# A change to a kernel

A Trainium2 kernel in raw Bass. Each change is traced through the code before it is run; then its result is given, and at the end why.

## The inputs

From the reference program:

~~~python
D_MODEL = 1024
BATCH = 1
SEQ = 512
DEPTH = 1
N_MIXERS = 2
D_FF = 4 * D_MODEL
EPS = 1e-6
GLA_HEADS = 4
GLA_DK = D_MODEL // 2
GLA_DV = D_MODEL
GLA_HEAD_K = GLA_DK // GLA_HEADS
GLA_HEAD_V = GLA_DV // GLA_HEADS
GLA_GATE_RANK = 16
GLA_GATE_NORM = 16.0
GLA_CHUNK = 64
GLA_IN = 2 * GLA_DK + 2 * GLA_DV + GLA_GATE_RANK
FOX_HEADS = 16
FOX_HEAD_DIM = D_MODEL // FOX_HEADS
FOX_BLOCK = 128
FOX_IN = 3 * D_MODEL + FOX_HEADS + D_MODEL
GDN_HEAD_K = 128
GDN_HEAD_V = 128
GDN_HEADS = D_MODEL // GDN_HEAD_V
GDN_CONV = 4
GDN_CHUNK = 64
GDN_QK_DIM = GDN_HEADS * GDN_HEAD_K
GDN_V_DIM = GDN_HEADS * GDN_HEAD_V
GDN_CONV_DIM = 2 * GDN_QK_DIM + GDN_V_DIM
ATT_HEAD_DIM = 128
ATT_HEADS = D_MODEL // ATT_HEAD_DIM
ATT_KV_HEADS = 2
ATT_Q_DIM = ATT_HEADS * ATT_HEAD_DIM
ATT_KV_DIM = ATT_KV_HEADS * ATT_HEAD_DIM
IDX_HEADS = 8
IDX_DIM = 64
TOPK_MAX = 256
Q_BLOCK = 128
ROPE_THETA = 500000.0
ROPE_FRACTION = 4
D_FF_2 = 4 * D_MODEL
_drawn_inputs = setup_inputs
def setup_inputs(seed=0):
    out = dict(first_inputs(seed))
    for name, value in second_inputs(seed + 1).items():
        if name != "x":
            out[name + "_2"] = value
    return out
def setup_inputs(seed=0):
    import zlib
    import numpy as np
    out = dict(_drawn_inputs(seed))
    spreads = {}
    factors = {'norm_mix_g_2': 3.689,
     'gdn_norm_g_2': 7.784,
     'q_norm_g_2': 8.0,
     'k_norm_g_2': 8.0,
     'norm_mlp_g_2': 11.252}
    for name, (base, spread) in spreads.items():
        noise = np.random.default_rng([zlib.crc32(name.encode()), seed]).standard_normal(out[name].shape)
        drawn = base * np.exp(spread * noise) if base else spread * noise
        out[name] = __import__('jax').numpy.asarray(drawn.astype(out[name].dtype))
    for name, factor in factors.items():
        out[name] = (out[name] * factor).astype(out[name].dtype)
    return out
~~~

## The kernel

This version passes the check below. Parts that the changes do not touch are left out, as marked.

~~~python
from contextlib import ExitStack
import numpy as np
import concourse.bass as bass
from concourse import mybir
F32 = mybir.dt.float32
F32R = mybir.dt.float32r
U32 = mybir.dt.uint32
ALU = mybir.AluOpType
ACT = mybir.ActivationFunctionType
AX = mybir.AxisListType
P = 128
SEQ, D, DFF = 512, 1024, 4096
KT = D // P
TT = SEQ // P
# ... lines 15 to 22 left out
GDN_H = 8
# ... lines 24 to 26 left out
AQ0 = GB0 + GDN_H
AK0 = AQ0 + D
AV0 = AK0 + 256
IQ0 = AV0 + 256
# ... lines 31 to 33 left out
GTB0 = GTA0 + D
CONV = 4
ATT_H, ATT_KV = 8, 2
# ... lines 37 to 40 left out
BIG = 1.0e30
G_MIX0, G_FFN0, G_FINAL, G_MIX1, G_MLP1 = 0, 8, 16, 24, 32
G_BGK, G_ON, G_GDN, G_QN, G_KN = 40, 44, 46, 47, 48
N_GAIN = 49
def host_constants():
# ... lines 46 to 53 left out
    ident = np.eye(P, dtype=np.float32)
# ... lines 55 to 68 left out
    ca, sa, pa = rope(SEQ, 32, P)
# ... lines 70 to 75 left out
def build(nc, t, out, const_square, const_wide, upto=99):
    with ExitStack() as ctx:
# ... lines 78 to 89 left out
        raw = [sb(f"raw{b}", [P, KT, P]) for b in range(2)]
        w_hi = [sb(f"w_hi{b}", [P, KT, P], F32R) for b in range(2)]
        w_lo = [sb(f"w_lo{b}", [P, KT, P], F32R) for b in range(2)]
        h_hi, h_lo = sb("h_hi", [P, KT, SEQ], F32R), sb("h_lo", [P, KT, SEQ], F32R)
        m_hi, m_lo = sb("m_hi", [P, KT, SEQ], F32R), sb("m_lo", [P, KT, SEQ], F32R)
        x = sb("x", [P, KT, SEQ])
        ident = sb("ident", [P, P])
        masks = sb("masks", [P, LEVELS + 2, P])
        swap_a, swap_i = sb("swap_a", [P, P]), sb("swap_i", [P, P])
# ... lines 99 to 101 left out
        eps = sb("eps", [P, 1])
        arena = sb("arena", [P, 22400])
        at = [0]
        def take(*shape):
            n = int(np.prod(shape))
            v = arena[:, at[0]:at[0] + n]
            at[0] += n
            assert at[0] <= 22400, at[0]
            if len(shape) == 2:
                v = v.rearrange("p (a b) -> p a b", a=shape[0])
            if len(shape) == 3:
                v = v.rearrange("p (a b c) -> p a b c", a=shape[0], b=shape[1])
            return v
        bank = [ctx.enter_context(nc.psum_tensor(f"bank{i}", [P, SEQ], F32)) for i in range(8)]
        g_bank, b = bank[0:2], bank[2:8]
# ... lines 117 to 120 left out
        sems("piece_in w_hi_ready w_ready phase_done x_in params_in consts_in out_done")
        raw_in = [sem(f"raw_in{i}") for i in range(2)]
        mm_done = [sem(f"mm_done{i}") for i in range(2)]
        bank_free = [sem(f"bank_free{i}") for i in range(2)]
        pieces_sent = [0]
        class Panel:
            def __init__(self, base, per, h, u):
                self.par = (base + u) % 2
                self.n = base + u + per * h
                self.k = (base + u - self.par) // 2 + (per // 2) * h
                self.key = (base, per, h, u)
            def next(self):
                base, per, h, u = self.key
                return Panel(base, per, h, u + 1)
        def load(sp, q, pieces):
            sp.wait_ge(s["w_ready"], q.n + 1)
            for i, (src, c) in enumerate(pieces):
                if i == len(pieces) - 1:
                    if i:
                        sp.wait_ge(s["piece_in"], 16 * pieces_sent[0])
                    sp.dma_start(raw[q.par][:, :, c:c + src.shape[2]], src).then_inc(raw_in[q.par], 16)
                else:
                    sp.dma_start(raw[q.par][:, :, c:c + src.shape[2]], src).then_inc(s["piece_in"], 16)
                    pieces_sent[0] += 1
        def act_split(act, q):
            act.wait_ge(raw_in[q.par], 16 * (q.k + 1))
            act.wait_ge(mm_done[q.par], q.k + 1)
            act.copy(w_hi[q.par][:], raw[q.par][:]).then_inc(s["w_hi_ready"], 1)
        def dve_split(dve, q):
# ... lines 150 to 155 stand in the diff
            for k in range(KT):
                if ready is not None:
                    pe.wait_ge(ready, count + k + 1)
                pe.matmul(g_bank[q.par][:], w_hi[q.par][:, k], hi[:, k], start=(k == 0), stop=False)
                pe.matmul(g_bank[q.par][:], w_hi[q.par][:, k], lo[:, k], start=False, stop=False)
                last = pe.matmul(g_bank[q.par][:], w_lo[q.par][:, k], hi[:, k], start=False, stop=(k == KT - 1))
            last.then_inc(mm_done[q.par], 1)
        def wait_panel(eng, q):
            eng.wait_ge(mm_done[q.par], q.k + 2)
        N_GK = 0
        N_GLA = 1
        N_WO0 = N_GLA + 6 * GLA_H
# ... lines 168 to 175 stand in the diff
        def rows(w):
            return w.rearrange("(k p) c -> p k c", p=P)
        def fence(eng, p):
            eng.drain().then_inc(s["phase_done"], 1)
            eng.wait_ge(s["phase_done"], 4 * p)
        at[0] = 0
        x_tok = take(TT, D)
        par_rows = take(2, P)
        sems("x_t x_s memsets par_t par_s")
        def sp_start(sp):
            gain_rows = [("l0_norm_mix", G_MIX0, 8), ("l0_norm_ffn", G_FFN0, 8), ("final_norm", G_FINAL, 8),
                         ("norm_mix_g_2", G_MIX1, 8), ("norm_mlp_g_2", G_MLP1, 8), ("l0_b_gk", G_BGK, 4),
                         ("l0_g_onorm", G_ON, 2), ("gdn_norm_g_2", G_GDN, 1), ("q_norm_g_2", G_QN, 1),
# ... lines 189 to 191 left out
            sp.dma_start(ident[:], const_square[:, 0:P]).then_inc(s["x_in"], 16)
            load(sp, Panel(N_GK, 0, 0, 0), [(rows(t["l0_w_in"])[:, :, GLA_G0:GLA_G0 + 16], 0),
# ... lines 194 to 203 left out
            sp.dma_start(swap_a[:], const_square[:, c0 + 8 * P:c0 + 9 * P]).then_inc(s["consts_in"], 16)
            sp.dma_start(swap_i[:], const_square[:, c0 + 9 * P:c0 + 10 * P]).then_inc(s["consts_in"], 16)
        PARAM_DMAS = 11
        def pe_start(pe):
            pe.sem_inc(mm_done[0], 1)
            pe.sem_inc(mm_done[1], 1)
            pe.wait_ge(s["x_in"], 32)
            for k in range(KT):
                if k >= 2:
                    pe.wait_ge(s["x_s"], k - 1)
                for tt in range(TT):
                    last = pe.transpose(b[k % 2][:, tt * P:(tt + 1) * P], x_tok[:, tt, k * P:(k + 1) * P], ident[:])
                last.then_inc(s["x_t"], 1)
            pe.wait_ge(s["params_in"], 16 * PARAM_DMAS)
            pe.transpose(b[2][:, 0:N_GAIN], par_rows[0:N_GAIN, 0, :], ident[0:N_GAIN, 0:N_GAIN]).then_inc(s["par_t"], 1)
            n = CONV * 24
            pe.transpose(b[3][:, 0:n], par_rows[0:n, 1, :], ident[0:n, 0:n]).then_inc(s["par_t"], 1)
        def act_start(act):
            for k in range(KT):
                act.wait_ge(s["x_t"], k + 1)
                act.copy(x[:, k], b[k % 2][:]).then_inc(s["x_s"], 1)
            act.wait_ge(s["par_t"], 1)
            act.copy(gains[:], b[2][:, 0:N_GAIN]).then_inc(s["par_s"], 1)
            act.wait_ge(s["par_t"], 2)
            act.copy(conv_w[:], b[3][:, 0:CONV * 24]).then_inc(s["par_s"], 1)
        def dve_start(dve):
            dve.sem_inc(s["w_ready"], 2)
            dve.sem_inc(bank_free[0], 1)
            dve.sem_inc(bank_free[1], 1)
            dve.memset(ones[:], 1.0).then_inc(s["memsets"], 1)
            dve.memset(eps[:], EPS).then_inc(s["memsets"], 1)
# ... lines 235 to 247 left out
        def act_norm(act, nm, bufs):
            sq, acc, r, hb = bufs
            i = nm.i
            for k in range(KT):
                if k >= 2:
                    act.wait_ge(s["n_acc"], KT * i + k - 1)
                act.activation(sq[:, k % 2], x[:, k], ACT.Square).then_inc(s["n_sq"], 1)
            act.wait_ge(s["n_ss"], i + 1)
            act.activation(r, b[0][:], ACT.Ln, scale=1.0 / D, bias=eps[:]).then_inc(s["n_ln"], 1)
            act.wait_ge(s["n_ln"], i + 1)
            act.activation(r, r, ACT.Exp, scale=-0.5).then_inc(s["n_r"], 1)
            if nm.split:
                for k in range(KT):
                    act.wait_ge(s["n_h"], KT * i + k + 1)
                    act.copy(h_hi[:, k], hb[:, k % 2]).then_inc(s["n_hi"], 1)
        def dve_norm(dve, nm, bufs):
            sq, acc, r, hb = bufs
            i = nm.i
            for k in range(KT):
# ... lines 267 to 269 left out
                else:
                    dve.wait_ge(s["n_acc"], KT * i + k)
                    dve.tensor_tensor(acc, acc, sq[:, k % 2], ALU.add).then_inc(s["n_acc"], 1)
# ... lines 273 to 287 left out
        def dve_norm_lo(dve, nm, hb, k):
            dve.wait_ge(s["n_hi"], KT * nm.j + k + 1)
            dve.tensor_tensor(h_lo[:, k], hb[:, k % 2], h_hi[:, k].bitcast(F32), ALU.subtract).then_inc(s["h_ready"], 1)
# ... lines 291 to 321 left out
        gla_sems = sems("q_in k_in v_in vt_ps vt_sb tg gate_r arg_r ab_r ex_r mlev_r slev at_r eb_r qe_r kd_r kdt_ps kdt_sb "
# ... lines 323 to 346 left out
        def act_gates(act):
# ... lines 348 to 350 left out
            act.copy(gk_low[0:GLA_RANK, :], g_bank[q.par][0:GLA_RANK, :]).then_inc(s["gkl"], 1)
            for h in range(GLA_H):
# ... lines 353 to 355 left out
                act.activation(gt[:, h % 2], b[h % 2][:], ACT.Abs,
                               bias=gains[:, G_BGK + h:G_BGK + h + 1]).then_inc(s["ga"], 1)
                act.wait_ge(s["ga"], h + 1)
                act.activation(gt[:, h % 2], gt[:, h % 2], ACT.Exp, scale=-1.0).then_inc(s["ge"], 1)
                act.wait_ge(s["ge"], h + 1)
                act.activation(gt[:, h % 2], gt[:, h % 2], ACT.Ln, bias=1.0).then_inc(s["gl"], 1)
        def dve_gates(dve):
# ... lines 363 to 365 left out
            dve.sem_inc(bank_free[q.par], 1)
            dve.wait_ge(s["gk_in"], 32)
            for h in range(GLA_H):
                dve.wait_ge(s["ga"], h + 1)
                dve.tensor_scalar(arg[:, h % 2], b[h % 2][:], gains[:, G_BGK + h:G_BGK + h + 1], 0.0,
                                  ALU.add, ALU.min).then_inc(s["gm"], 1)
                dve.wait_ge(s["gm"], h + 1)
                dve.wait_ge(s["gl"], h + 1)
                dve.tensor_tensor(arg[:, h % 2], arg[:, h % 2], gt[:, h % 2], ALU.subtract).then_inc(s["gd"], 1)
                dve.wait_ge(s["gd"], h + 1)
                dve.tensor_tensor_scan(b_all[:, h], keep, arg[:, h % 2], 0.0, ALU.mult, ALU.add).then_inc(s["gscan"], 1)
                dve.wait_ge(s["gscan"], h + 1)
                dve.tensor_scalar(b_all[:, h], b_all[:, h], 1.0 / GLA_GATE_NORM, None, ALU.mult).then_inc(s["gbs"], 1)
            dve.sem_inc(s["gla_done"], 1)
# ... lines 380 to 386 left out
        def pe_part(pe, q, i):
            if i == 0:
                pe.wait_ge(s["w_ready"], q.n + 3)
                pe.wait_ge(bank_free[q.par], q.k + 1)
            for k in (2 * i, 2 * i + 1):
                pe.matmul(g_bank[q.par][:], w_hi[q.par][:, k], h_hi[:, k], start=(k == 0), stop=False)
                pe.matmul(g_bank[q.par][:], w_hi[q.par][:, k], h_lo[:, k], start=False, stop=False)
                last = pe.matmul(g_bank[q.par][:], w_lo[q.par][:, k], h_hi[:, k], start=False, stop=(k == KT - 1))
            if i == 3:
                last.then_inc(mm_done[q.par], 1)
        def pe_gla(pe):
            for u in range(6):
                pe_panel(pe, Panel(N_GLA, 12, 0, u), h_hi, h_lo)
            def body(hp2, e, front):
# ... lines 401 to 406 left out
                pe.wait_ge(s["q_in"], h + 1)
# ... lines 408 to 463 left out
        def act_gla(act):
# ... lines 465 to 497 left out
            def body(hp2, e, front):
                h = 2 * hp2 + e
                yb = head_in[e][:, 2:4]
                def q(u):
                    return Panel(N_GLA, 12, hp2, 6 * (e + 1) + u)
                if front:
                    act_split(act, q(1))
                decay(h, 2)
                for xh in range(2):
                    act.wait_ge(s["vt_ps"], 2 * h + xh + 1)
                    act.copy(v_tok[:, :, xh * P:(xh + 1) * P], tiles(b[4 + xh][:])).then_inc(s["vt_sb"], 1)
                decay(h, 3)
                if front:
                    q_evac(h + 1, e + 1, 0, q(0))
                    act_split(act, q(2))
                decay(h, 4)
                decay(h, 5)
                if front:
                    q_evac(h + 1, e + 1, 1, q(1))
                    act_split(act, q(3))
                decay(h, 6)
                if front:
                    act_split(act, q(4))
                act.wait_ge(s["kdt_ps"], h + 1)
                act.copy(kd_tok, tiles(b[2][:])).then_inc(s["kdt_sb"], 1)
                if front:
                    act_split(act, q(5))
                    q_evac(h + 1, e + 1, 4, q(4))
                    act_split(act, q(6))
                for xh in range(2):
                    act.wait_ge(s["o_ps"], 2 * h + xh + 1)
                    act.activation(osq[:, xh], b[2 + xh][:], ACT.Square).then_inc(s["osq_r"], 1)
                act.wait_ge(s["on_ps"], h + 1)
                act.activation(rb, b[4][:], ACT.Ln, scale=1.0 / GLA_V, bias=eps[:]).then_inc(s["oln"], 1)
                act.wait_ge(s["oln"], h + 2)
                act.activation(rb, rb, ACT.Exp, scale=-0.5).then_inc(s["or_r"], 1)
                if front:
                    decay(h + 1, 0)
                    decay(h + 1, 1)
                    to_start(h + 1)
                    q_evac(h + 1, e + 1, 5, q(5))
                for xh in range(2):
                    act.wait_ge(s["y2"], 2 * h + xh + 1)
                    act.copy(m_hi[:, bass.ds(2 * h + xh, 1)].rearrange("p a t -> p (a t)"), yb[:, xh]).then_inc(s["y_hi"], 1)
            gla_heads(act, body)
        def dve_gla(dve):
            def evac(g, e, u, q):
                dst = head_in[e % 2][:, u]
                if u < 4:
                    wait_panel(dve, q)
                    dve.tensor_copy(dst, g_bank[q.par][:]).then_inc(s["v_in"], 1)
                    dve.wait_ge(s["v_in"], 2 * g + u - 1)
                    dve.sem_inc(bank_free[q.par], 1)
                else:
                    dve.wait_ge(s["tg"], 2 * g + u - 3)
                    dve.scalar_tensor_tensor(dst, dst, 1.0, g_bank[q.par][:], ALU.add, ALU.mult).then_inc(bank_free[q.par], 1)
            def exponent(g, i):
# ... lines 555 to 559 left out
                dve.tensor_tensor(arg[:, i % 2].rearrange("p (c t) -> p c t", t=w), v,
                                  v[:, :, c:c + 1].broadcast_to([P, SEQ // w, w]), ALU.subtract).then_inc(s["arg_r"], 1)
# ... lines 562 to 569 left out
            def body(hp2, e, front):
# ... lines 571 to 593 left out
                for c in range(NCH - 1):
# ... lines 595 to 599 left out
                    else:
                        dve.wait_ge(s["st_r"], (NCH - 1) * h + c)
                        e1 = CHUNK * (c + 1) - 1
                        dve.scalar_tensor_tensor(state[:, c + 1], state[:, c], eb[:, e1:e1 + 1], u,
                                                 ALU.mult, ALU.add).then_inc(s["st_r"], 1)
# ... lines 605 to 608 left out
                dve.tensor_tensor(osq[:, 0], osq[:, 0], osq[:, 1], ALU.add).then_inc(s["osum"], 1)
# ... lines 610 to 627 left out
            dve.sem_inc(s["y1"], 2)
            gla_heads(dve, body)
        def pool_gla(pool):
            with pool.Fori(0, GLA_H // 2) as hp2:
                for e in range(2):
                    h = 2 * hp2 + e
                    qf, kf = head_in[e][:, 0], head_in[e][:, 1]
                    def add(lv):
                        pool.wait_ge(s["sm_r"], LEVELS * h + lv + 1)
                        pool.wait_ge(s["at_r"], NL * h + lv + 1)
                        pool.tensor_tensor(a_t, a_t, tiles(sm[:, lv % 2]), ALU.add).then_inc(s["at_r"], 1)
                    pool.wait_ge(s["q_in"], h + 1)
# ... lines 640 to 672 left out
        def dve_wout(dve, base):
            with dve.Fori(0, KT // 2) as m:
                for u in range(2):
# ... lines 676 to 679 left out
                    dve.tensor_tensor(xm, xm, g_bank[q.par][:], ALU.add).then_inc(bank_free[q.par], 1)
# ... lines 681 to 695 left out
        def act_mlp(act, base, i, bufs, ends):
            rl, sq = bufs
            n = KT * GROUPS * i
            def group(g, no_next):
                for u in range(16):
# ... lines 701 to 703 left out
                    if u < 8:
                        wait_panel(act, q)
                        act.wait_ge(s["hid_ready"], n + KT * g + u + 1)
                        act.activation(rl[:, u % 2], g_bank[q.par][:], ACT.Relu).then_inc(s["rl"], 1)
# ... lines 708 to 710 left out
                        act.copy(m_hi[:, u], sq[:, u % 2]).then_inc(s["hid_hi"], 1)
# ... lines 712 to 715 left out
        def dve_mlp(dve, base, i, bufs, ends):
            rl, sq = bufs
            n = KT * GROUPS * i
            def group(g, no_next):
                for u in range(16):
# ... lines 721 to 723 left out
                    if u < 8:
                        dve.wait_ge(s["rl"], n + KT * g + u + 1)
                        dve.tensor_tensor(sq[:, u % 2], rl[:, u % 2], rl[:, u % 2], ALU.mult).then_inc(s["sqr"], 1)
                        dve.sem_inc(bank_free[q.par], 1)
                        dve.wait_ge(s["sqr"], n + KT * g + u + 1)
                        dve.wait_ge(s["hid_hi"], n + KT * g + u + 1)
                        dve.tensor_tensor(m_lo[:, u], sq[:, u % 2], m_hi[:, u].bitcast(F32),
                                          ALU.subtract).then_inc(s["hid_ready"], 1)
                    else:
                        wait_panel(dve, q)
                        dve.tensor_tensor(x[:, u - 8], x[:, u - 8], g_bank[q.par][:], ALU.add).then_inc(bank_free[q.par], 1)
                dve.sem_inc(s["down_done"], 1)
            with dve.Fori(0, GROUPS - ends) as g:
# ... lines 737 to 741 left out
        def pe_out(pe, y_tok):
            for tt in range(TT):
                for hf in range(2):
# ... lines 745 to 747 left out
                    for k in range(4):
                        last = pe.transpose(b[i % 2][:, k * P:(k + 1) * P], x[:, 4 * hf + k, tt * P:(tt + 1) * P], ident[:])
                    last.then_inc(s["y_ps"], 1)
        def act_out(act, y_tok):
            for i in range(2 * TT):
                act.wait_ge(s["y_ps"], i + 1)
                act.copy(y_tok[:, i // 2, (i % 2) * 512:(i % 2 + 1) * 512], b[i % 2][:]).then_inc(s["y_sb"], 1)
# ... lines 755 to 760 left out
        at[0] = 22400 - (SEQ + TT * 40 + ATT_H * SEQ)
        kept0 = at[0]
        gb = take(SEQ)
        gb_tok = take(TT, 40)
        o_att = take(ATT_H, SEQ)
        at[0] = 0
        ca, sa, ci, si = take(SEQ), take(SEQ), take(SEQ), take(SEQ)
        keep2 = take(SEQ)
        ak = take(2, SEQ)
        v_key = [take(TT, P) for _ in range(ATT_KV)]
        sel = take(1280)
# ... lines 772 to 785 stand in the diff
        n_max, r_sum = take(TT), take(TT)
        hp = take(4)
        small = take(SEQ)
        ik = take(SEQ)
        sc = take(1152)
        av = take(2, SEQ)
        gtmp = take(3, SEQ)
        lg = gtmp[:, 0:2]
        top8 = take(3, 8)
        assert at[0] <= kept0, (at[0], kept0)
        off = [0, 128, 384, 768]
        koff = [0, 512, 896, 1152]
        sems("t_in in1 z_ga z_ge z_gl z_gt z_mx z_sp z_g z_gb z_ea z_b wt_ps wt_sb gbt_ps gbt_sb "
             "r_sq r_ss r_ln r_r r_y rp_ps rp_cc rp_ss rp_out av_ps av_sb lg_ps lg_r lg_a sc_m mx8 rp8 sel_r zsel "
             "aq_in gtb_in s_ps ms_r nm_r nms ex_a rs_r pn_r pt_ps pt_sb pv_ps att_done")
        def sp_in1(sp):
            w = rows(t["w_in_2"][0])
# ... lines 803 to 809 stand in the diff
                    sp.wait_ge(s["phase_done"], 16)
                    for j, dst in enumerate((ca, sa, ci, si, keep2)):
                        sp.dma_start(dst, const_wide[j]).then_inc(s["t_in"], 16)
                    for j, n in enumerate(("dt_bias_2", "a_log_2")):
                        sp.dma_start(hp[0:GDN_H, j:j + 1], t[n].rearrange("a d -> d a")).then_inc(s["t_in"], 16)
        def pe_rms(pe, c, bk):
            pe.wait_ge(s["r_sq"], c + 1)
            pe.matmul(bk[:], ones[:], sq128, start=True, stop=True).then_inc(s["r_ss"], 1)
        def act_rms(act, c, src, bk):
            if isinstance(c, int) and c == 0:
                pass
            else:
                act.wait_ge(s["r_ss"], c)
                act.wait_ge(s["r_y"], c)
            act.activation(sq128, src, ACT.Square).then_inc(s["r_sq"], 1)
            act.wait_ge(s["r_ss"], c + 1)
            act.activation(r128, bk[:], ACT.Ln, scale=1.0 / P, bias=eps[:]).then_inc(s["r_ln"], 1)
            act.wait_ge(s["r_ln"], c + 1)
            act.activation(r128, r128, ACT.Exp, scale=-0.5).then_inc(s["r_r"], 1)
        def dve_rms(dve, c, src, gain):
            dve.wait_ge(s["r_r"], c + 1)
            dve.scalar_tensor_tensor(src, src, gains[:, gain:gain + 1], r128, ALU.mult, ALU.mult).then_inc(s["r_y"], 1)
        def pe_rope(pe, c, src, swap):
            if not (isinstance(c, int) and c == 0):
                pe.wait_ge(s["rp_ss"], c)
            pe.matmul(b[5][:], swap[:], src, start=True, stop=True).then_inc(s["rp_ps"], 1)
        def pool_rope(pool, c, src, cos):
            if not (isinstance(c, int) and c == 0):
                pool.wait_ge(s["rp_out"], c)
            pool.tensor_tensor(rp_c, src, cos, ALU.mult).then_inc(s["rp_cc"], 1)
        def dve_rope(dve, c, src, sin):
            if not (isinstance(c, int) and c == 0):
                dve.wait_ge(s["rp_out"], c)
            dve.wait_ge(s["rp_ps"], c + 1)
            dve.tensor_tensor(rp_s, b[5][:], sin, ALU.mult).then_inc(s["rp_ss"], 1)
            dve.wait_ge(s["rp_cc"], c + 1)
            dve.wait_ge(s["rp_ss"], c + 1)
            dve.tensor_tensor(src, rp_c, rp_s, ALU.add).then_inc(s["rp_out"], 1)
        idx_ropes = [(0, ik)] + [(1 + j, iqs[:, j]) for j in range(4)]
        def pe_in1(pe):
            for u in range(10):
                pe_panel(pe, Panel(N_IN1, 0, 0, u), h_hi, h_lo, s["h_ready"] if u == 0 else None, 2 * KT)
                if u == 1:
                    pe.wait_ge(s["in1"], 1)
                    for tt in range(TT):
                        last = pe.transpose(b[0][:, tt * P:(tt + 1) * P], small[:, tt * P:(tt + 1) * P], ident[:])
# ... lines 856 to 858 left out
            for tt in range(TT):
                last = pe.transpose(b[1][:, tt * 40:(tt + 1) * 40], gb[0:40, tt * P:(tt + 1) * P], ident[0:40, 0:40])
# ... lines 861 to 864 left out
            for c, src in idx_ropes:
                pe_rope(pe, c, src, swap_i)
            for i in range(2):
                pe_rms(pe, i, b[4])
            for i in range(2):
                pe.wait_ge(s["r_y"], i + 1)
                pe_rope(pe, 5 + i, ak[:, i], swap_a)
            for i in range(2):
                pe.wait_ge(s["in1"], 9 + i)
                for tt in range(TT):
                    last = pe.transpose(b[2 + i][:, tt * P:(tt + 1) * P], av[:, i, tt * P:(tt + 1) * P], ident[:])
                last.then_inc(s["av_ps"], 1)
            pe.wait_ge(s["wt_sb"], 1)
            pe.wait_ge(s["rp_out"], 5)
            i = 0
            for q in range(1, TT):
                for hh in range(IDX_H):
                    if i >= 2:
                        pe.wait_ge(s["lg_r"], i - 1)
                    else:
                        pe.wait_ge(s["gbt_sb"], 1)
# ... lines 886 to 892 stand in the diff
                q = Panel(N_IN1, 0, 0, u)
                act_split(act, q.next())
                wait_panel(act, q)
                act.copy(dst[u], g_bank[q.par][:]).then_inc(s["in1"], 1)
                act.wait_ge(s["in1"], u + 1)
                act.sem_inc(bank_free[q.par], 1)
                if u == 1:
                    act.wait_ge(s["wt_ps"], 1)
                    act.mul(w_tok, tiles(b[0][:])[:, :, 64:64 + IDX_H], (IDX_H * IDX_D) ** -0.5).then_inc(s["wt_sb"], 1)
                    act.wait_ge(s["t_in"], 16 * 7)
                    g = gtmp[0:GDN_H, 0]
                    act.activation(g, small[0:GDN_H, :], ACT.Abs, bias=hp[0:GDN_H, 0:1]).then_inc(s["z_ga"], 1)
                    act.activation(hp[0:GDN_H, 2:3], hp[0:GDN_H, 1:2], ACT.Exp).then_inc(s["z_ea"], 1)
                    act.wait_ge(s["z_ga"], 1)
                    act.activation(g, g, ACT.Exp, scale=-1.0).then_inc(s["z_ge"], 1)
                    act.wait_ge(s["z_ge"], 1)
                    act.activation(g, g, ACT.Ln, bias=1.0).then_inc(s["z_gl"], 1)
                    act.wait_ge(s["z_b"], 1)
                    act.activation(gb[32:32 + GDN_H, :], small[32:32 + GDN_H, :], ACT.Tanh, scale=0.5).then_inc(s["z_gt"], 1)
            act.wait_ge(s["gbt_ps"], 1)
            act.copy(gb_tok, b[1][:, 0:TT * 40].rearrange("p (t c) -> p t c", t=TT)).then_inc(s["gbt_sb"], 1)
            for i in range(2):
                act_rms(act, i, ak[:, i], b[4])
# ... lines 916 to 921 stand in the diff
                dve_split(dve, Panel(N_IN1, 0, 0, u).next())
                if u == 1:
                    g, m = gtmp[0:GDN_H, 0], gtmp[0:GDN_H, 1]
                    dve.wait_ge(s["in1"], 1)
                    dve.wait_ge(s["t_in"], 16 * 7)
                    dve.tensor_scalar(m, small[0:GDN_H, :], hp[0:GDN_H, 0:1], 0.0, ALU.add, ALU.max).then_inc(s["z_mx"], 1)
                    dve.wait_ge(s["z_mx"], 1)
                    dve.wait_ge(s["z_gl"], 1)
                    dve.tensor_tensor(m, m, g, ALU.add).then_inc(s["z_sp"], 1)
# ... lines 931 to 935 left out
                    dve.tensor_tensor_scan(gb[0:GDN_H, :], keep2[0:GDN_H, :], m, 0.0, ALU.mult, ALU.add).then_inc(s["z_gb"], 1)
                    dve.wait_ge(s["z_gt"], 1)
                    bt = gb[32:32 + GDN_H, :]
                    dve.tensor_scalar(bt, bt, 1.0, 0.5, ALU.add, ALU.mult).then_inc(s["z_gb"], 1)
                    dve.sem_inc(s["z_b"], 1)
            for c, src in idx_ropes:
                dve_rope(dve, c, src, si)
            for i in range(2):
                dve_rms(dve, i, ak[:, i], G_KN)
            for i in range(2):
                dve_rope(dve, 5 + i, ak[:, i], sa)
# ... lines 947 to 949 left out
            for q in range(1, TT):
                n = P * (q + 1)
                acc = sc[:, sco[q]:sco[q] + n]
                for hh in range(IDX_H):
                    dve.wait_ge(s["lg_ps"], i + 1)
                    w = w_tok[:, q, hh:hh + 1]
                    if hh == 0:
# ... lines 957 to 960 left out
                        dve.sem_inc(s["lg_a"], 1)
                    else:
# ... lines 963 to 966 left out
                        dve.tensor_tensor(acc, acc, lgt, ALU.add).then_inc(s["lg_a"], 1)
                    i += 1
            dve.wait_ge(s["sc_m"], 3)
            with dve.Fori(0, TOPK // 8):
# ... lines 971 to 977 left out
            for q in range(1, TT):
                n = P * (q + 1)
                dve.tensor_scalar(sel[:, off[q]:off[q] + n], sc[:, sco[q]:sco[q] + n], TAKEN, 1.0,
                                  ALU.is_equal, ALU.subtract).then_inc(s["sel_r"], 1)
            dve.wait_ge(s["sel_r"], 3)
            dve.wait_ge(s["zsel"], 2)
        def pool_in1(pool):
            pool.wait_ge(s["t_in"], 16 * 7)
            pool.wait_ge(s["in1"], 6)
            for c, src in idx_ropes:
                pool_rope(pool, c, src, ci)
            for i in range(2):
                pool.wait_ge(s["r_y"], i + 1)
                pool_rope(pool, 5 + i, ak[:, i], ca)
            pool.memset(sel[:, 0:P], 0.0).then_inc(s["zsel"], 1)
            pool.wait_ge(s["zsel"], 1)
            pool.affine_select(out=sel[:, 0:P], in_=sel[:, 0:P], compare_op=ALU.is_ge, fill=-1.0, base=0,
# ... lines 995 to 1095 stand in the diff
        tz = take(2, SEQ)
        zg = take(2, SEQ)
        kbe, q_dec = take(SEQ), take(SEQ)
        pick = take(2, P)
        gc_b, be_b, eg_b = take(SEQ), take(SEQ), take(SEQ)
        sq2 = take(2, SEQ)
        kb = take(SEQ)
        dec = take(TT, P)
        ek = take(SEQ)
        a_tr = take(TT, P)
# ... lines 1106 to 1125 left out
        def sp_gdn(sp):
            w = rows(t["w_in_2"][0])
            with sp.Fori(0, GDN_H // 2) as hp2:
                for e in range(2):
                    for u, c in enumerate((QKV0, QKV0 + 1024, QKV0 + 2048, Z0, GTA0)):
                        load(sp, Panel(N_GDN, 10, hp2, 5 * e + u), [(w[:, :, bass.ds(c + P * e + 2 * P * hp2, P)], 0)])
        def gdn_heads(eng, body):
            with eng.Fori(0, GDN_H // 2 - 1) as hp2:
                body(hp2, 0, True)
                body(hp2, 1, True)
            body(GDN_H // 2 - 1, 0, True)
# ... lines 1137 to 1143 left out
        def pe_gdn(pe):
# ... lines 1145 to 1151 left out
            def body(hp2, e, front):
# ... lines 1153 to 1264 left out
        def act_conv_in(act, g, q, u):
            wait_panel(act, q)
            act.wait_ge(s["ub0"], 3 * g + u + 1)
            act.copy(ub[:, CONV - 1:CONV - 1 + SEQ], g_bank[q.par][:]).then_inc(s["c_in"], 1)
            act.wait_ge(s["c_in"], 3 * g + u + 1)
            act.sem_inc(bank_free[q.par], 1)
        def act_tanh(act, i, par, src):
            if not (isinstance(i, int) and i < 2):
                act.wait_ge(s["tz_d"], i - 1)
            act.activation(tz[:, par], src, ACT.Tanh, scale=0.5).then_inc(s["tz_t"], 1)
        def act_l2(act, g, banks):
            for i in range(2):
                act.wait_ge(s["l_ss"], 2 * g + i + 1)
                act.activation(rr[:, i], banks[i][:], ACT.Ln, scale=0.25, bias=eps[:]).then_inc(s["l_ln"], 1)
            for i in range(2):
                act.wait_ge(s["l_ln"], 2 * g + i + 1)
                act.activation(rr[:, i], rr[:, i], ACT.Exp, scale=-0.5).then_inc(s["l_r"], 1)
        def act_bcast(act, g, i, bk):
            act.wait_ge(s["bc_ps"], 2 * g + i + 1)
            act.copy(gc_b if i == 0 else be_b, bk[:]).then_inc(s["bc_sb"], 1)
        def act_gdn(act):
# ... lines 1286 to 1297 left out
            for i in range(2):
                act.wait_ge(s["c_s"], i + 1)
                act.activation(sq2[:, i], qkv[:, i], ACT.Square).then_inc(s["l_sq"], 1)
# ... lines 1301 to 1303 left out
            act.activation(ek, ek, ACT.Exp, scale=-1.0).then_inc(s["ek_b"], 1)
            act.sem_inc(s["oo_ln"], 1)
            def body(hp2, e, front):
# ... lines 1307 to 1313 left out
                def tok(i):
                    act.wait_ge(s["tok_ps"], 3 * h + i + 1)
                    act.copy((vb_tok, kbe_tok, kdec_tok)[i], tiles(b[(4, 5, 4)[i]][:])).then_inc(s["tok_sb"], 1)
# ... lines 1317 to 1343 left out
                for f in range(2):
                    act.copy(u_m[:, 2 * f:2 * f + 2], tiles(b[2 * f + 1][:])[:, 2 * f:2 * f + 2]).then_inc(s["u_sb"], 1)
                act.copy(w_t, b[4][:]).then_inc(s["u_sb"], 1)
                if front:
                    act_split(act, q(3))
                    act.wait_ge(s["c_s"], 3 * g + 1)
                    act.activation(sq2[:, 0], qkv[:, o], ACT.Square).then_inc(s["l_sq"], 1)
# ... lines 1351 to 1353 left out
                    act.activation(sq2[:, 1], qkv[:, o + 1], ACT.Square).then_inc(s["l_sq"], 1)
# ... lines 1355 to 1365 left out
                act.activation(o_sq, y_m.rearrange("p t c -> p (t c)"), ACT.Square).then_inc(s["oo_sq"], 1)
                if front:
                    act.wait_ge(s["ek_a"], g + 1)
                    act.activation(ek, ek, ACT.Exp, scale=-1.0).then_inc(s["ek_b"], 1)
# ... lines 1370 to 1383 left out
        def dve_gdn(dve):
# ... lines 1385 to 1467 left out
            def body(hp2, e, front):
# ... lines 1469 to 1690 left out
            dve.sem_inc(s["att_done"], 1)
# ... lines 1692 to 1730 left out
~~~

## The check

Each version is built for the chip and then run in the instruction-level simulator with its race detector on. The run must end, and the outputs must be finite and agree with the reference within bounds. A version can fail by a data race, a semaphore race, a deadlock, NaN or inf, wrong values, a read of memory that it has not written, or a refusal by the build. The simulator fills memory that was never written with NaN and refuses most reads of bytes that still belong to an earlier tile.

## Change 1, to the kernel above

~~~diff
--- before.py
+++ after.py
@@ -150,6 +150,11 @@
             dve.wait_ge(s["w_hi_ready"], q.n + 1)
             dve.tensor_tensor(w_lo[q.par][:], raw[q.par][:], w_hi[q.par][:].bitcast(F32),
                               ALU.subtract).then_inc(s["w_ready"], 1)
+        def pool_split(pool, q):
+            pool.wait_ge(s["w_ready"], q.n + 2)
+            pool.wait_ge(s["w_hi_ready"], q.n + 1)
+            pool.tensor_tensor(w_lo[q.par][:], raw[q.par][:], w_hi[q.par][:].bitcast(F32),
+                               ALU.subtract).then_inc(s["w_ready"], 1)
         def pe_panel(pe, q, hi, lo, ready=None, count=0):
             pe.wait_ge(s["w_ready"], q.n + 3)
             pe.wait_ge(bank_free[q.par], q.k + 1)
@@ -168,8 +173,8 @@
         N_FF0 = N_WO0 + KT
         GROUPS = DFF // D
         N_IN1 = N_FF0 + 16 * GROUPS
-        N_ATT = N_IN1 + 10
-        N_GDN = N_ATT + 2 * ATT_H
+        N_ATT = N_IN1 + 10 + ATT_H
+        N_GDN = N_ATT + ATT_H
         N_WO1 = N_GDN + 5 * GDN_H
         N_FF1 = N_WO1 + KT
         N_END = N_FF1 + 16 * GROUPS
@@ -772,14 +777,13 @@
         r0 = at[0]
         ms = take(1280)
         p_t = take(1280)
-        aq = take(SEQ)
+        aq = take(2, SEQ)
         r1, at[0] = at[0], r0
         iqs = take(4, SEQ)
         at[0] = r0
         nb2 = norm_bufs()
         assert at[0] <= r1
         at[0] = r1
-        gtb = take(SEQ)
         rp_c, rp_s = take(SEQ), take(SEQ)
         r128, sq128 = take(SEQ), take(SEQ)
         w_tok = take(TT, IDX_H)
@@ -803,7 +807,7 @@
             first = Panel(N_IN1, 0, 0, 0)
             load(sp, first, [(w[:, :, c:c + 32], d) for c, d in ((GA0, 0), (GB0, 32), (IW0, 64), (GTA0, 96))])
             load(sp, Panel(N_IN1, 0, 0, 1), [(w[:, :, IK0:IK0 + IDX_D], 0), (w[:, :, IK0:IK0 + IDX_D], IDX_D)])
-            cols = [IQ0 + P * i for i in range(4)] + [AK0, AK0 + P, AV0, AV0 + P]
+            cols = [IQ0 + P * i for i in range(4)] + [AK0, AK0 + P, AV0, AV0 + P] + [GTB0 + P * i for i in range(ATT_H)]
             for i, c in enumerate(cols):
                 load(sp, Panel(N_IN1, 0, 0, 2 + i), [(w[:, :, c:c + P], 0)])
                 if i == 0:
@@ -886,7 +890,10 @@
                     r = slice(IDX_D * (hh % 2), IDX_D * (hh % 2) + IDX_D)
                     pe.matmul(b[i % 2][:, 0:P * (q + 1)], iqs[r, hh // 2, q * P:(q + 1) * P], ik[r, 0:P * (q + 1)],
                               start=True, stop=True).then_inc(s["lg_ps"], 1)
+                    pe_part(pe, Panel(N_IN1, 0, 0, 10 + i // 4), i % 4)
                     i += 1
+            for u in range(10 + i // 4, 10 + ATT_H):
+                pe_panel(pe, Panel(N_IN1, 0, 0, u), h_hi, h_lo)
         def act_in1(act):
             dst = [small, ik] + [iqs[:, j] for j in range(4)] + [ak[:, 0], ak[:, 1], av[:, 0], av[:, 1]]
             for u in range(10):
@@ -916,6 +923,13 @@
             for i in range(2):
                 act.wait_ge(s["av_ps"], i + 1)
                 act.copy(v_key[i], tiles(b[2 + i][:])).then_inc(s["av_sb"], 1)
+            for h in range(ATT_H):
+                q = Panel(N_IN1, 0, 0, 10 + h)
+                act_split(act, q.next())
+                wait_panel(act, q)
+                act.activation(o_att[:, h], g_bank[q.par][:], ACT.Tanh, scale=0.5).then_inc(s["gtb_in"], 1)
+                act.wait_ge(s["gtb_in"], h + 1)
+                act.sem_inc(bank_free[q.par], 1)
         def dve_in1(dve):
             dve.memset(gb[0:64, :], 0.0).then_inc(s["z_b"], 1)
             for u in range(10):
@@ -995,101 +1009,129 @@
                                pattern=[[-1, P]], channel_multiplier=1).then_inc(s["zsel"], 1)
             sco = [None, 0, 256, 640]
             for q in range(1, TT):
+                for u in range(3 * q + 8, min(3 * q + 11, 18)):
+                    pool_split(pool, Panel(N_IN1, 0, 0, u))
                 pool.wait_ge(s["lg_a"], IDX_H * q)
                 d = sc[:, sco[q] + P * q:sco[q] + P * (q + 1)]
                 pool.affine_select(out=d, in_=d, compare_op=ALU.is_ge, fill=NOT_CAUSAL, base=0,
                                    pattern=[[-1, P]], channel_multiplier=1).then_inc(s["sc_m"], 1)
+            pool_split(pool, Panel(N_IN1, 0, 0, 18))
         HPK = ATT_H // ATT_KV
+        def att_heads(eng, body):
+            with eng.Fori(0, HPK // 2) as pair:
+                body(pair, 0, 0, True)
+                body(pair, 1, 0, True)
+            for pair in range(HPK // 2, ATT_H // 2):
+                body(pair, 0, 1, True)
+                body(pair, 1, 1, pair < ATT_H // 2 - 1)
         def sp_att(sp):
             w = rows(t["w_in_2"][0])
-            for kv in range(ATT_KV):
-                with sp.Fori(0, HPK) as j:
-                    for u, c in enumerate((AQ0, GTB0)):
-                        load(sp, Panel(N_ATT + 2 * HPK * kv, 2, j, u), [(w[:, :, bass.ds(c + HPK * kv * P + P * j, P)], 0)])
+            with sp.Fori(0, ATT_H // 2) as pair:
+                for e in range(2):
+                    load(sp, Panel(N_ATT, 2, pair, e), [(w[:, :, bass.ds(AQ0 + P * e + 2 * P * pair, P)], 0)])
         def pe_att(pe):
-            for kv in range(ATT_KV):
-                with pe.Fori(0, HPK) as j:
-                    h = j + HPK * kv
-                    for u in range(2):
-                        pe_panel(pe, Panel(N_ATT + 2 * HPK * kv, 2, j, u), h_hi, h_lo)
-                    pe.wait_ge(s["att_done"], h + 1)
-                    pe_rms(pe, h + 2, b[4])
-                    pe.wait_ge(s["r_y"], h + 3)
-                    pe_rope(pe, h + 7, aq, swap_a)
-                    pe.wait_ge(s["rp_out"], h + 8)
-                    for q in range(TT):
-                        pe.matmul(b[q][:, 0:P * (q + 1)], aq[:, q * P:(q + 1) * P], ak[:, kv, 0:P * (q + 1)],
-                                  start=True, stop=True).then_inc(s["s_ps"], 1)
-                    pe.wait_ge(s["pn_r"], TT * h + TT)
-                    for k in range(TT):
-                        for q in range(k, TT):
-                            last = pe.transpose(b[k][:, (q - k) * P:(q - k + 1) * P],
-                                                ms[:, off[q] + k * P:off[q] + (k + 1) * P], ident[:])
-                        last.then_inc(s["pt_ps"], 1)
-                    for k in range(TT):
-                        pe.wait_ge(s["pt_sb"], TT * h + k + 1)
-                        last = pe.matmul(b[4][:, k * P:SEQ], v_key[kv][:, k, :], p_t[:, koff[k]:koff[k] + SEQ - k * P],
-                                         start=(k == 0), stop=(k == TT - 1), skip_group_check=True)
-                    last.then_inc(s["pv_ps"], 1)
+            pe_panel(pe, Panel(N_ATT, 2, 0, 0), h_hi, h_lo)
+            pe_rms(pe, 2, b[5])
+            pe.wait_ge(s["r_y"], 3)
+            pe_rope(pe, 7, aq[:, 0], swap_a)
+            def body(pair, e, kv, front):
+                h = 2 * pair + e
+                pe.wait_ge(s["rp_out"], h + 8)
+                for q in range(TT):
+                    pe.matmul(b[q][:, 0:P * (q + 1)], aq[:, e, q * P:(q + 1) * P], ak[:, kv, 0:P * (q + 1)],
+                              start=True, stop=True).then_inc(s["s_ps"], 1)
+                if front:
+                    for i in range(4):
+                        pe_part(pe, Panel(N_ATT, 2, pair, e + 1), i)
+                    pe_rms(pe, h + 3, b[5])
+                pe.wait_ge(s["pn_r"], TT * h + TT)
+                for k in range(TT):
+                    for q in range(k, TT):
+                        last = pe.transpose(b[k][:, (q - k) * P:(q - k + 1) * P],
+                                            ms[:, off[q] + k * P:off[q] + (k + 1) * P], ident[:])
+                    last.then_inc(s["pt_ps"], 1)
+                if front:
+                    pe.wait_ge(s["r_y"], h + 4)
+                    pe_rope(pe, h + 8, aq[:, 1 - e], swap_a)
+                pe.wait_ge(s["att_done"], h + 1)
+                for k in range(TT):
+                    pe.wait_ge(s["pt_sb"], TT * h + k + 1)
+                    last = pe.matmul(b[4][:, k * P:SEQ], v_key[kv][:, k, :], p_t[:, koff[k]:koff[k] + SEQ - k * P],
+                                     start=(k == 0), stop=(k == TT - 1), skip_group_check=True)
+                last.then_inc(s["pv_ps"], 1)
+            att_heads(pe, body)
         def act_att(act):
-            for kv in range(ATT_KV):
-                with act.Fori(0, HPK) as j:
-                    h = j + HPK * kv
-                    for u in range(2):
-                        q = Panel(N_ATT + 2 * HPK * kv, 2, j, u)
-                        act_split(act, q.next())
-                        wait_panel(act, q)
-                        if u == 0:
-                            act.wait_ge(s["att_done"], h + 1)
-                            act.copy(aq, g_bank[q.par][:]).then_inc(s["aq_in"], 1)
-                            act.wait_ge(s["aq_in"], h + 1)
-                        else:
-                            act.activation(gtb, g_bank[q.par][:], ACT.Tanh, scale=0.5).then_inc(s["gtb_in"], 1)
-                            act.wait_ge(s["gtb_in"], h + 1)
-                        act.sem_inc(bank_free[q.par], 1)
-                    act_rms(act, h + 2, aq, b[4])
-                    for q in range(TT):
-                        act.wait_ge(s["nms"], h + 1)
-                        m = ms[:, off[q]:off[q] + P * (q + 1)]
-                        act.activation(m, m, ACT.Exp, scale=P ** -0.5, bias=n_max[:, q:q + 1],
-                                       accum_out=r_sum[:, q:q + 1]).then_inc(s["ex_a"], 1)
-                    for k in range(TT):
-                        act.wait_ge(s["pt_ps"], TT * h + k + 1)
-                        act.copy(p_t[:, koff[k]:koff[k] + SEQ - k * P], b[k][:, 0:SEQ - k * P]).then_inc(s["pt_sb"], 1)
+            def q_in(g, par, q):
+                act_split(act, q.next())
+                wait_panel(act, q)
+                act.copy(aq[:, par], g_bank[q.par][:]).then_inc(s["aq_in"], 1)
+                act.wait_ge(s["aq_in"], g + 1)
+                act.sem_inc(bank_free[q.par], 1)
+                act.wait_ge(s["r_ss"], g + 2)
+                act.activation(sq128, aq[:, par], ACT.Square).then_inc(s["r_sq"], 1)
+            def rsqrt(g):
+                act.wait_ge(s["r_ss"], g + 3)
+                act.wait_ge(s["r_y"], g + 2)
+                act.activation(r128, b[5][:], ACT.Ln, scale=1.0 / P, bias=eps[:]).then_inc(s["r_ln"], 1)
+                act.wait_ge(s["r_ln"], g + 3)
+                act.activation(r128, r128, ACT.Exp, scale=-0.5).then_inc(s["r_r"], 1)
+            q_in(0, 0, Panel(N_ATT, 2, 0, 0))
+            rsqrt(0)
+            def body(pair, e, kv, front):
+                h = 2 * pair + e
+                if front:
+                    q_in(h + 1, 1 - e, Panel(N_ATT, 2, pair, e + 1))
+                for q in range(TT):
+                    act.wait_ge(s["nms"], h + 1)
+                    m = ms[:, off[q]:off[q] + P * (q + 1)]
+                    act.activation(m, m, ACT.Exp, scale=P ** -0.5, bias=n_max[:, q:q + 1],
+                                   accum_out=r_sum[:, q:q + 1]).then_inc(s["ex_a"], 1)
+                if front:
+                    rsqrt(h + 1)
+                for k in range(TT):
+                    act.wait_ge(s["pt_ps"], TT * h + k + 1)
+                    act.copy(p_t[:, koff[k]:koff[k] + SEQ - k * P], b[k][:, 0:SEQ - k * P]).then_inc(s["pt_sb"], 1)
+            att_heads(act, body)
         def dve_att(dve):
-            for kv in range(ATT_KV):
-                with dve.Fori(0, HPK) as j:
-                    h = j + HPK * kv
-                    for u in range(2):
-                        dve_split(dve, Panel(N_ATT + 2 * HPK * kv, 2, j, u).next())
-                    dve_rms(dve, h + 2, aq, G_QN)
-                    dve_rope(dve, h + 7, aq, sa)
-                    for q in range(TT):
-                        dve.wait_ge(s["s_ps"], TT * h + q + 1)
-                        n = P * (q + 1)
-                        m = ms[:, off[q]:off[q] + n]
-                        dve.scalar_tensor_tensor(m, sel[:, off[q]:off[q] + n], BIG, b[q][:, 0:n],
-                                                 ALU.mult, ALU.add).then_inc(s["ms_r"], 1)
-                    for q in range(TT):
-                        dve.wait_ge(s["ms_r"], TT * h + q + 1)
-                        dve.tensor_reduce(n_max[:, q:q + 1], ms[:, off[q]:off[q] + P * (q + 1)], AX.X, ALU.max,
-                                          negate=True).then_inc(s["nm_r"], 1)
-                    dve.wait_ge(s["nm_r"], TT * h + TT)
-                    dve.tensor_scalar(n_max, n_max, P ** -0.5, None, ALU.mult).then_inc(s["nms"], 1)
-                    dve.wait_ge(s["ex_a"], TT * h + TT)
-                    dve.reciprocal(r_sum, r_sum).then_inc(s["rs_r"], 1)
-                    dve.wait_ge(s["rs_r"], h + 1)
-                    for q in range(TT):
-                        m = ms[:, off[q]:off[q] + P * (q + 1)]
-                        dve.tensor_scalar(m, m, r_sum[:, q:q + 1], None, ALU.mult).then_inc(s["pn_r"], 1)
-                    dve.wait_ge(s["pv_ps"], h + 1)
-                    dve.wait_ge(s["gtb_in"], h + 1)
-                    dve.scalar_tensor_tensor(o_att[:, bass.ds(h, 1)].rearrange("p a t -> p (a t)"), gtb, 1.0, b[4][:],
-                                             ALU.add, ALU.mult).then_inc(s["att_done"], 1)
+            dve.wait_ge(s["w_ready"], N_ATT + 3)
+            dve_split(dve, Panel(N_ATT, 2, 0, 0).next())
+            dve_rms(dve, 2, aq[:, 0], G_QN)
+            dve_rope(dve, 7, aq[:, 0], sa)
+            def body(pair, e, kv, front):
+                h = 2 * pair + e
+                for q in range(TT):
+                    dve.wait_ge(s["s_ps"], TT * h + q + 1)
+                    n = P * (q + 1)
+                    m = ms[:, off[q]:off[q] + n]
+                    dve.scalar_tensor_tensor(m, sel[:, off[q]:off[q] + n], BIG, b[q][:, 0:n],
+                                             ALU.mult, ALU.add).then_inc(s["ms_r"], 1)
+                for q in range(TT):
+                    dve.wait_ge(s["ms_r"], TT * h + q + 1)
+                    dve.tensor_reduce(n_max[:, q:q + 1], ms[:, off[q]:off[q] + P * (q + 1)], AX.X, ALU.max,
+                                      negate=True).then_inc(s["nm_r"], 1)
+                dve.wait_ge(s["nm_r"], TT * h + TT)
+                dve.tensor_scalar(n_max, n_max, P ** -0.5, None, ALU.mult).then_inc(s["nms"], 1)
+                if front:
+                    dve_split(dve, Panel(N_ATT, 2, pair, e + 1).next())
+                dve.wait_ge(s["ex_a"], TT * h + TT)
+                dve.reciprocal(r_sum, r_sum).then_inc(s["rs_r"], 1)
+                dve.wait_ge(s["rs_r"], h + 1)
+                for q in range(TT):
+                    m = ms[:, off[q]:off[q] + P * (q + 1)]
+                    dve.tensor_scalar(m, m, r_sum[:, q:q + 1], None, ALU.mult).then_inc(s["pn_r"], 1)
+                if front:
+                    dve_rms(dve, h + 3, aq[:, 1 - e], G_QN)
+                    dve_rope(dve, h + 8, aq[:, 1 - e], sa)
+                dve.wait_ge(s["pv_ps"], h + 1)
+                o = o_att[:, bass.ds(h, 1)].rearrange("p a t -> p (a t)")
+                dve.scalar_tensor_tensor(o, o, 1.0, b[4][:], ALU.add, ALU.mult).then_inc(s["att_done"], 1)
+            att_heads(dve, body)
         def pool_att(pool):
-            with pool.Fori(0, ATT_H) as h:
-                pool.wait_ge(s["r_y"], h + 3)
-                pool_rope(pool, h + 7, aq, ca)
+            with pool.Fori(0, ATT_H // 2) as pair:
+                for e in range(2):
+                    h = 2 * pair + e
+                    pool.wait_ge(s["r_y"], h + 3)
+                    pool_rope(pool, h + 7, aq[:, e], ca)
         at[0] = 0
         ub = take(SEQ + CONV)
         qkv = take(2 * 3, SEQ)
~~~

### Trace

1. The hunks, in order.
   - `pool_split` is new: Pool writes `w_lo` and increments `w_ready`.
   - `N_ATT` becomes `N_IN1 + 18`, and `N_GDN` becomes `N_ATT + 8`.
   - `aq` gets two slots and the `gtb` buffer goes.
   - `cols` gains eight GTB panels.
   - PE puts `pe_part` calls between the indexer matmuls.
   - ACT writes tanh into `o_att` for panels 10..17.
   - Pool splits panels 11..18.
   - Attention is reordered with a one-head lead. Its RMS moves from `b[4]` to `b[5]`, and the DVE waits on `gtb_in` go.

2. Panel numbering. The old `N_GDN` was `N_IN1 + 10 + 16`, and the new one is `N_IN1 + 18 + 8`, so both are +26 and later phases keep their counts. SP loads 2 + 8 + 8 = 18 panels in in1, then 8 in attention. PE uses panels 0..9 in the first loop. With 24 logits (i = 0..23), `10 + i // 4` covers panels 10..15. The tail `range(16, 18)` covers 16 and 17. Attention covers `N_ATT` + 0, then + h + 1 for h = 0..6. All eight are used once.

3. Does every panel get exactly one split? On ACT, in1 splits 1..10 and the new loop splits 11..18. `q_in(0)` splits `N_ATT+1`, and `q_in(h+1)` splits `N_ATT+h+2`, up to `N_ATT+8 = N_GDN`. On the w_lo side, DVE does 1..10. Pool does q=1: 11,12,13; q=2: 14,15,16; q=3: `range(17, 18)`, so 17; then 18. DVE then does `N_ATT+1` and `N_ATT+h+2`. No gap and no repeat.

4. Can two engines race on `w_ready`? It starts at 2, so split n brings it to n+3. Pool's first wait for u=11 is `q.n + 2` = N_IN1+13, which is DVE's split of panel 10. DVE resumes only after `dve.wait_ge(s["w_ready"], N_ATT + 3)`, which is Pool's split of panel 18. Each handover is a wait, so each value has one producer. Closed.

5. Are Pool's writes of `w_lo` safe? `w_hi_ready` n+1 follows ACT's wait `mm_done >= q.k + 1`, which covers the matmuls of panel n-2. The raw tile is refilled only at `w_ready >= q.n + 1`, after the split of n-2. All operands are SBUF, which Pool may access. Each Q7 core works on its own partitions, so no core reads another's bytes here. The output dtype is F32R. The Trainium skill does not say that a Pool tensor_tensor is barred from it, and whether the unprinted Pool lines already write it is not shown. This stays a small risk.

6. Is there a cycle in in1? At i=0 PE needs panel 10, split by DVE in the u=9 trip. ACT reaches its new loop after `av_ps`, which PE increments before the logits. At h=0 ACT splits 11, needing panel 9, then waits for panel 10, which ends at i=3. At i=4 PE needs panel 11, which Pool splits before its `lg_a` wait. Split 13 needs the panel 11 matmuls, i=7. Pool then waits `lg_a >= 8`, which the printed DVE loop gives without waiting for Pool. Split 14 is needed only at i=16. Split 16 needs panel 14, i=19, then `lg_a` 16; split 17 needs panel 15, i=23. `lg_a` 24 depends on logits whose panels 14 and 15 are already split. Split 18 needs panel 16 from the PE tail. No cycle. The increments of `lg_r` are left out; the printed DVE wait on `lg_ps` places the logit reads on DVE.

7. Does split 18 wait for a load issued only in `sp_att`? It does, but the old DVE split of panel 10 in in1 likewise needed the first load of the old `sp_att`. Its `load` waits only for `w_ready` 19 (relative), the split of panel 16. Closed.

8. `o_att` is written in in1. It lies in the kept block from 17632, above `assert at[0] <= kept0`. ACT writes slot h from panel 10+h, column GTB0 + P*h, the right head. DVE no longer waits on `gtb_in`. However, ACT itself waits `gtb_in >= h + 1` in in1 before all later work, and DVE waits `ex_a` from later ACT Exps before reading `o`. Every slot is therefore ordered. The value (tanh + 1) * `b[4]` is unchanged.

9. Space. `r1 - r0` grows from 1280+1280+512 = 3072 to 3584 floats, and removing `gtb` returns 512. The net is zero. `aq` lies at r0+2560, beyond `iqs` (2048). Its overlap with the norm buffers concerns a norm finished before `aq` is first written in attention.

10. `b[5]` is now shared by RMS and rope. For the first use, `pe_rms(pe, 2, b[5])` must follow DVE's rope 6 read. PE waited on `lg_r` in the logits loop, and DVE had waited `rp_ss >= 7` before those logits. In the body, `pe_rms(h+3)` follows PE's wait `rp_out >= h + 8`. `pe_rope(h+8)` follows `r_y >= h + 4`, which follows `r_r`, which follows ACT's `r_ln` wait, so the Ln read of `b[5]` is over. Ordered both ways.

11. First trip, h=0. PE waits `rp_out` 8 and issues the scores, the panel `N_ATT+1` parts, and RMS 3. The panel needs `w_ready` N_ATT+4, from DVE's opening split. ACT splits `N_ATT+2`, copies `aq[:,1]`, squares it (`r_ss >= 3`, `r_sq` = 4), then does the Exps. DVE gives `nms` = 1, splits `N_ATT+2`, waits `ex_a` 4, and gives `pn_r` 4. ACT's `rsqrt(1)` needs `r_ss` 4, which PE gives before its `pn_r` wait. DVE's RMS needs `r_r` 4. PE transposes, waits `r_y` 4 and ropes with `rp_ps` 9. Pool gives `rp_cc` 9 after `r_y` 4. Only then does DVE wait `pv_ps` 1. PE waits `att_done >= 1`, the same seed value the old body asked for at h=0. No cycle.

12. Middle trip, h=3 (pair=1, e=1): `Panel(N_ATT, 2, 1, 2)` is N_ATT+4 and its next is +5. ACT copies into `aq[:,0]`, last read by head 2's scores. `mm_done` for panel +4 comes from PE instructions issued after those scores, and matmuls complete in program order by the Trainium skill's TensorE page. Pool's read of it ended before `rp_out` 10, awaited by PE. Head 4 uses kv=1 from `pair=2`, as HPK=4 requires. Last trip, h=7: front is False, so nothing is split or roped in it, and Pool's eight ropes match.

13. Remaining reuse.
    - `ms` for h+1 is written after `pv_ps` h+1, past the transposes.
    - `p_t` copies wait on `pt_ps`, issued after the previous PV matmuls.
    - Scores overwrite `b[0..3]` after PV waited on `pt_sb`.
    - `b[4]` is guarded by PE's `att_done` wait.
    - `r128` is guarded by `r_y >= g + 2`, and `sq128` by `r_ss >= g + 2`.
    - `n_max` is rewritten after `ex_a`, and `r_sum` after `nms`, which follows DVE's own `pv_ps` wait and hence `pn_r`.

14. No fault appears in the printed lines. The riskiest new access is the RMS write into `b[5]`, closed by `pe.wait_ge(s["rp_out"], h + 8)` and `pe.wait_ge(s["r_y"], h + 4)`. Next is `w_ready` shared by two engines, closed by the wait for `N_ATT + 3`. What remains is Pool's F32R output and the omitted lines. The forecast is a pass.

Verdict before the run: it passes the check (chance of passing: 84 in 100).

### Result

The version passed the check.

## Why change 1 passed

A near version failed with a semaphore race:

~~~text
SemaphoreRace: DVE (I-8461) increments semaphore 102:w_ready from 118 to 119 and is not ordered after SP (I-10652)'s wait for it >= 118, which can be met by Pool (I-10477) (incremented it to 118) and also by this update: on hardware the wait may pass after either.
~~~

From that version to this one:

~~~diff
--- before.py
+++ after.py
@@ -152,4 +152,5 @@
                               ALU.subtract).then_inc(s["w_ready"], 1)
         def pool_split(pool, q):
+            pool.wait_ge(s["w_ready"], q.n + 2)
             pool.wait_ge(s["w_hi_ready"], q.n + 1)
             pool.tensor_tensor(w_lo[q.par][:], raw[q.par][:], w_hi[q.par][:].bitcast(F32),
@@ -1093,4 +1094,5 @@
             att_heads(act, body)
         def dve_att(dve):
+            dve.wait_ge(s["w_ready"], N_ATT + 3)
             dve_split(dve, Panel(N_ATT, 2, 0, 0).next())
             dve_rms(dve, 2, aq[:, 0], G_QN)
~~~

The easiest place to break was the handover of `w_ready` between the two engines that now write `w_lo`. Recounted, `N_IN1` = 97 and `N_ATT` = 115. With the seed of 2, the split of panel n brings the count to n+3. Pool's last split, `pool_split(pool, Panel(N_IN1, 0, 0, 18))`, is panel 115 and gives 118. DVE's opening split in `dve_att` is panel 116 and gives 119.

SP's `sp.wait_ge(s["w_ready"], q.n + 1)` for panel 117 asks for 118. It guards the refill of the `raw` half that Pool reads for panel 115.

DVE's other wait, `w_hi_ready`, counts ACT's copies only and does not show that Pool has finished. `dve.wait_ge(s["w_ready"], N_ATT + 3)` waits for exactly 118 and closes this.

The near version lacked that line, and its message names these three: Pool incrementing to 118, DVE going to 119, and SP waiting for 118. By the code, DVE's increment could then meet SP's wait while Pool still read `raw`. That overwrite could follow, but is not shown.

The other added line, in `pool_split`, orders Pool after DVE's panel 107 (count 110). The message shows no failure there. The deciding rule comes from the message: a wait must not be satisfiable by different, unordered increments.

On a chip. No chip run of this version is shown, and a pass in the simulator leaves that open.

The trace in hindsight. The forecast was right. Step 4 decided it: "Each handover is a wait, so each value has one producer", with DVE resuming at `N_ATT + 3` = 118, the value in the near version's message. Step 14 ranked the `b[5]` reuse above this handover, while the near version's failure was at the handover; both were closed by the lines quoted. Step 6 rested on left-out `lg_r` increments, step 10 leaned on the same ones, and step 11 on an `att_done` seed whose surroundings are left out. The result settles for the checker the doubt in step 5 about Pool writing an F32R tile, and the cycle doubts of steps 6 and 11.

To carry over. When part of a chain of increments on one counting semaphore moves to another engine, check at each handover, in both directions, that the new producer's first increment is ordered after the old producer's last one, or after the waits that the old one's counts meet; a wait for the old producer's last count gives this. A wait on a different stage's counter need not supply that order; here `w_hi_ready` does not.
